# A change to a kernel

A Trainium2 kernel in raw Bass. Each change is traced through the code before it is run; then its result is given, and at the end why.

## The inputs

From the reference program:

~~~python
D_MODEL = 1024
BATCH = 1
SEQ = 512
DEPTH = 2
N_A_LAYERS = DEPTH // 2
N_B_LAYERS = DEPTH - N_A_LAYERS
EPS = 1e-6
A_HEADS = 8
A_DK = 128
A_DV = 256
A_QK_W = A_HEADS * A_DK
A_V_W = A_HEADS * A_DV
A_CONV_CH = 2 * A_QK_W + A_V_W
A_IN_W = A_CONV_CH + A_V_W + 2 * A_HEADS
CONV_W = 4
CHUNK = 64
B_Q_HEADS = 32
B_KV_HEADS = 4
B_GROUP = B_Q_HEADS // B_KV_HEADS
B_HD = 64
B_W = B_Q_HEADS * B_HD
B_KV_W = B_KV_HEADS * B_HD
WINDOW = 128
BLOCK = 128
N_BUCKETS = 32
MAX_DIST = 128
N_MIXERS = 2
POOL_WINDOWS = (2, 4, 8, 16)
N_POOL_GROUPS = len(POOL_WINDOWS)
POOL_GROUP_DIM = D_MODEL // N_POOL_GROUPS
CONV_KERNEL = 31
D_FF = ((8 * D_MODEL // 3 + 255) // 256) * 256
RMS_EPS = 1e-6
LN_EPS = 1e-5
FFN_RESIDUAL_WEIGHT = 0.5
N_POOL_LAYERS = len(range(0, DEPTH, N_MIXERS))
N_CONV_LAYERS = len(range(1, DEPTH, N_MIXERS))
_drawn_inputs = setup_inputs
def setup_inputs(seed=0):
    out = dict(first_inputs(seed))
    for name, value in second_inputs(seed + 1).items():
        if name != "x":
            out[name + "_2"] = value
    return out
def setup_inputs(seed=0):
    import zlib
    import numpy as np
    out = dict(_drawn_inputs(seed))
    spreads = {}
    factors = {'a_norm': 2.756,
     'a_o_gain': 4.891,
     'kv_norm': 8.0,
     'k_gain': 8.0,
     'b_norm': 8.0,
     'b_q_gain': 8.0,
     'b_sinks': 64.0,
     'pool_b_2': 200.0,
     'conv_b_pw1_2': 200.0,
     'conv_b_dw_2': 200.0,
     'conv_ln_b_2': 200.0,
     'conv_b_pw2_2': 200.0,
     'norm_g_2': 8.0,
     'ffn_w_in_2': 4.272,
     'ffn_w_out_2': 4.262,
     'pool_w_2': 2.956,
     'pool_scale_2': 32.184,
     'conv_w_pw1_2': 35.339,
     'conv_w_dw_2': 35.662,
     'conv_ln_g_2': 64.0,
     'conv_w_pw2_2': 26.998}
    for name, (base, spread) in spreads.items():
        noise = np.random.default_rng([zlib.crc32(name.encode()), seed]).standard_normal(out[name].shape)
        drawn = base * np.exp(spread * noise) if base else spread * noise
        out[name] = __import__('jax').numpy.asarray(drawn.astype(out[name].dtype))
    for name, factor in factors.items():
        out[name] = (out[name] * factor).astype(out[name].dtype)
    return out
~~~

## The kernel

This version passes the check below. Parts that the changes do not touch are left out, as marked.

~~~python
import math
from contextlib import ExitStack
import numpy as np
import concourse.bass as bass
from concourse import mybir
F32 = mybir.dt.float32
F32R = mybir.dt.float32r
ACT = mybir.ActivationFunctionType
ALU = mybir.AluOpType
P = 128
D = 1024
T = 512
KC = D // P
TC = T // P
A_HEADS, A_DK, A_DV, TAPS = 8, 128, 256, 4
# ... lines 16 to 19 left out
B_HEADS, B_KV, B_HD = 32, 4, 64
# ... lines 21 to 35 left out
A_TILES = "IIII" + A_BODY * (A_PAIRS - 1) + "IIOO"
# ... lines 37 to 40 left out
T_KV = len(A_TILES)
T_B = T_KV + 2
T_FF = [len(TILES)]
# ... lines 44 to 57 left out
CHUNK_CREDIT, SPLIT_CREDIT, IN_CREDIT, OUT_CREDIT = 1, 2, 4, 8
def chunks_before(t):
    return sum(CHUNKS[k] for k in TILES[:t])
def in_before(t):
    return 2 * TILES[:t].count("I")
# ... lines 63 to 66 left out
def at(f, t, i, period):
    return f(t) if i is None else i * (f(t + period) - f(t)) + f(t)
# ... lines 69 to 73 left out
    def begin(self, eng, done=0):
        if done < self.n:
            eng.sem_inc(self.sem, self.n - done)
        self.next = -done
    def done(self, name, ins):
        assert self.names[self.next % self.n] == name, (name, self.names[self.next % self.n])
        self.next += 1
        ins.then_inc(self.sem, 1)
    def wait(self, eng, name, i=0):
        eng.wait_ge(self.sem, i * self.n + (self.n + self.pos[name] + 1))
    def before(self, eng, name, i=0):
        eng.wait_ge(self.sem, i * self.n + (self.pos[name] + 1))
# ... lines 86 to 93 left out
PARAMS = {}
# ... lines 95 to 108 left out
def build(nc, x, a_norm, a_w_in, a_conv, a_A_log, a_dt_bias, a_o_gain, a_w_out, kv_norm, w_kv,
# ... lines 110 to 113 left out
    with ctx:
# ... lines 115 to 124 left out
        a_hi = sb("a_hi", [P, 2, 2, T], F32R)
# ... lines 126 to 128 left out
        ones = sb("ones", [P, P])
# ... lines 130 to 135 left out
        eps = sb("eps", [P, 4])
# ... lines 137 to 161 left out
            qkv = sb("qkv", [P, 8, T], into=s)
            qn = sb("qn", [P, 2, T], into=s)
            square = sb("square", [P, 4, T], into=s)
# ... lines 165 to 175 left out
            z_gate = sb("z_gate", [P, 4, T], into=s)
# ... lines 177 to 182 left out
        o_out = v_beta[:].rearrange("p a c v -> p (a c v)").rearrange("p (n t) -> p n t", t=T)
        with ExitStack() as s:
# ... lines 185 to 189 left out
            head_ones = sb("head_ones", [P, P], into=s)
# ... lines 191 to 193 left out
            q_sq = sb("q_sq", [P, 2, T], into=s)
# ... lines 195 to 199 left out
            zb_gate = sb("zb_gate", [P, 2, 2, T], into=s)
# ... lines 201 to 229 left out
        ps = ctx.enter_context(nc.psum_tensor("ps", [P, 8, T], F32))
# ... lines 231 to 234 left out
        in_free = sem("in_free")
        out_free = sem("out_free")
        pair_ready = sem("pair_ready")
        a_hi_ready = sem("a_hi_ready")
# ... lines 239 to 249 left out
        kv_h_read = sem("kv_h_read")
# ... lines 251 to 261 left out
        def col(name, k):
            c = PARAMS[name] + k
            return cols[:, c:c + 1]
# ... lines 265 to 273 left out
        def round_tile(act, t, i=None, period=0):
            act.wait_ge(raw_loaded[t % 2], at(lambda u: 16 * (u // 2 + 1), t, i, period))
            if t >= 2 or i is not None:
                act.wait_ge(chunk_done, at(lambda u: chunks_before(u - 1) + CHUNK_CREDIT, t, i, period))
            nc.scalar.activation(w_hi[:, t % 2], w_raw[:, t % 2], ACT.Copy).then_inc(hi_done, 1)
        def split_tile(dve, t, i=None, period=0):
            dve.wait_ge(hi_done, at(lambda u: u + 1, t, i, period))
            nc.vector.tensor_tensor(w_lo[:, t % 2], w_raw[:, t % 2], w_hi[:, t % 2].bitcast(F32),
                                    ALU.subtract).then_inc(lo_done, 1)
        def arriving(pe, h_from, wh, wl, banks, read=None, behind={}):
# ... lines 284 to 296 left out
        def products(dst, terms):
            for k, (wh, wl, xh, xl) in enumerate(terms):
                last = k == len(terms) - 1
# ... lines 300 to 303 left out
        def pe_tile(pe, t, i=None, period=0, h_from=None, all_free=False, between=None, read=None, behind={}):
            kind, slot = TILES[t], t % 2
            pe.wait_ge(lo_done, at(lambda u: u + 1 + SPLIT_CREDIT, t, i, period))
            wh, wl = w_hi[:, slot], w_lo[:, slot]
            if kind == "I":
                bank = 2 * ((in_before(t) // 2) % 2)
                pe.wait_ge(in_free, at(in_before, t, i, period) + (IN_CREDIT if all_free else IN_CREDIT - 2))
                if h_from is not None:
                    arriving(pe, h_from, wh, wl, (bank, bank + 1), read, behind)
                    return
                for c in range(2):
                    terms = []
                    for k in range(KC):
                        w = slice(k * 256 + c * P, k * 256 + c * P + P)
                        terms.append((wh[:, w], wl[:, w], h_hi[:, k], h_lo[:, k]))
                    products(ps[:, bank + c], terms).then_inc(chunk_done, 1)
                    if c == 0 and between is not None:
                        between()
            else:
                pe.wait_ge(pair_ready, at(lambda u: pairs_before(u) + 1, t, i, period))
                buf = pairs_before(t) % 2
                for n in range(8):
                    pe.wait_ge(out_free, at(out_before, t, i, period) + (n - 4 + OUT_CREDIT + 1))
                    terms = []
                    for k in range(2):
                        w = slice(k * D + n * P, k * D + n * P + P)
                        terms.append((wh[:, w], wl[:, w], a_hi[:, buf, k], a_lo[:, buf, k]))
                    products(ps[:, 4 + n % 4], terms).then_inc(chunk_done, 1)
# ... lines 332 to 346 left out
        def in_all_free(eng, t, i=None, period=0):
            eng.wait_ge(in_free, at(in_before, t, i, period) + IN_CREDIT)
# ... lines 349 to 360 left out
        def pe_sums(pe, m, t, bank=6):
            out_all_free(pe, t)
            pe.wait_ge(total_ready, m + 1 if m < LN_STAT else m)
            for c in range(TC):
                ins = nc.tensor.matmul(ps[:, bank, c:c + 1], n_sum[:, c * P:c * P + P], ones[:, 0:1], start=True, stop=True)
            ins.then_inc(stat_ready, 1)
# ... lines 367 to 369 left out
        def pe_spread(pe, m):
            pe.wait_ge(wide_ready, SPREAD.index(m) + 1)
            for c in range(TC):
                ins = nc.tensor.matmul(ps[:, 7, c * P:c * P + P], n_rb[:, c * P:c * P + P], ident[:],
                                       start=True, stop=True)
            ins.then_inc(bcast_ready, 1)
        def act_root(act, m, e=0, bank=6):
# ... lines 377 to 380 left out
            nc.scalar.activation(tok[:, 0:4], ps[:, bank, 0:4], ACT.Sqrt, bias=eps[:, e:e + 1],
                                 scale=1.0 / D).then_inc(root_ready, 1)
# ... lines 383 to 434 left out
        def act_h(act, q, after={}):
            for n in range(KC):
                act.wait_ge(hf_ready, 8 * SCALED.index(q) + n + 1)
                nc.scalar.activation(h_hi[:, n], n_h[:, n % 2], ACT.Copy).then_inc(h_hi_ready, 1)
                if n in after:
                    after[n]()
        def act_gained(act, m, q, t, gain, last=None):
            for n in range(KC):
                out_added(act, t, n)
                nc.scalar.activation(h_hi[:, n], xT[:, n], ACT.Copy, scale=col(*gain(n))).then_inc(h_hi_ready, 1)
                if n == KC - 1 and last is not None:
                    round_tile(act, last)
                if n >= 2:
                    act.wait_ge(sum_ready, 7 * m + n - 1)
                else:
                    act.wait_ge(stat_ready, m)
                nc.scalar.activation(n_sq[:, n % 2], xT[:, n], ACT.Square).then_inc(sq_ready, 1)
# ... lines 452 to 472 left out
        heads = (0, 1)
# ... lines 474 to 477 left out
        gates_act = Marks(sem("gates_act"), ["abc", "beta", "abs", "exp", "ln", "alog", "grow", "brow", "cum", "kdec", "last"])
        gates_pe = Marks(sem("gates_pe"), ["abT", "ab", "cum", "total", "grow", "brow"])
        a_pe = Marks(sem("a_pe"), [f"ss{c}" for c in (2, 3, 0, 1)]
# ... lines 481 to 489 left out
        a_act = Marks(sem("a_act"), [f"sq{c}" for c in (2, 3, 0, 1)] + [f"ln{c}" for c in (2, 3, 0, 1)]
                      + [f"rs{c}" for c in (2, 3, 0, 1)]
                      + [f"eg{a}" for a in heads] + [f"d{a}" for a in heads]
# ... lines 493 to 500 stand in the diff
                      + ["P3", "vb00", "vb01", "U3", "T3", "P4", "vb10", "vb11", "U4", "T4"]
                      + ["P5", "U5", "P6", "U6"]
# ... lines 503 to 505 left out
        a_gp = Marks(sem("a_gp"), [f"msk{a}" for a in heads] + ["zero"] + [f"osum{a}" for a in heads])
        QKV = range(8)
        n_act = Marks(sem("n_act"), [f"silu{c}" for c in QKV])
        n_dve = Marks(sem("n_dve"), [f"cv{c + u}{j}" for c in QKV[::2] for j in range(TAPS) for u in range(2)])
        def a_tile_at(k, i):
            if isinstance(i, int) and i == A_PAIRS - 1 and k >= 6:
                return T_KV - 8 + k, None, 0
            return 4 + k, i, NA
        def last_pair(i):
            return isinstance(i, int) and i == A_PAIRS - 1
# ... lines 516 to 553 left out
        def act_decays(act):
            g = gate
            for u, row in enumerate(("grow", "brow")):
                gates_pe.wait(act, row)
                gates_act.done(row, nc.scalar.activation(k_dec[0:A_HEADS, u], ps[0:A_HEADS, 4 + u], ACT.Copy))
            gates_dve.wait(act, "neg")
            cum = ps[:, 6, 0:32].rearrange("p (c h) -> p c h", h=8)
            tot = ps[:, 6, 32:64].rearrange("p (c h) -> p c h", h=8)
            gates_act.done("cum", nc.scalar.activation(g["beta_exp"][:], cum, ACT.Exp))
            gates_act.done("kdec", nc.scalar.activation(g["k_decay"][:], g["t3"][:], ACT.Exp))
            gates_act.done("last", nc.scalar.activation(g["last"][:], tot, ACT.Exp))
        def dve_gates(dve):
# ... lines 566 to 584 left out
            gates_act.wait(dve, "ln")
# ... lines 586 to 600 left out
            gates_dve.done("be", v.tensor_tensor(g["beta_exp"][:], g["beta_exp"][:], g["beta"][:], ALU.mult))
# ... lines 602 to 605 left out
        def pe_filler(pe, tiles, i=None, period=0, h_from=None):
            def parts():
                for u in tiles:
# ... lines 609 to 615 stand in the diff
                        continue
                    for c in range(2):
                        pe.wait_ge(in_free, at(in_before, u, i, period) + (c - 1 + IN_CREDIT))
# ... lines 619 to 646 left out
        def pe_a(pe, i):
            mm, tr = nc.tensor.matmul, nc.tensor.transpose
# ... lines 649 to 654 left out
            for c in (2, 3, 0, 1):
                a_act.wait(pe, f"sq{c}", i)
# ... lines 657 to 663 left out
            for a in heads:
# ... lines 665 to 667 left out
                a_pe.done(f"qk{a}", ins)
            fill(2)
            for a in heads:
# ... lines 671 to 678 stand in the diff
                    n_act.before(pe, "silu7", i)
# ... lines 680 to 710 stand in the diff
                       start=True, stop=True)
# ... lines 712 to 728 stand in the diff
            a_pe.done("X6", ins)
            fill(2)
# ... lines 731 to 735 left out
            for c in range(TC):
                for a in heads:
                    b = ps[:, 4 + a, 0:A_DV]
                    if c:
                        a_dve.wait(pe, f"S{c - 1}{a}", i)
                        a_act.wait(pe, f"nw{a}", i)
                    ins = mm(b, v(inv_T, a, c), v_beta[:, a, c], start=True, stop=c == 0)
# ... lines 743 to 749 stand in the diff
                        a_act.wait(pe, "nw1", i)
                    for d in range(2):
# ... lines 752 to 754 left out
                        ins = mm(b, v_new[:, a, d * P:d * P + P], v(qk_T, a, c), start=c == 0, stop=True)
                    a_pe.done(f"o{c}{a}", ins)
                if c < TC - 1:
# ... lines 758 to 768 stand in the diff
        def act_take_q(act, c, i):
            if isinstance(i, int) and i < 0:
# ... lines 771 to 774 left out
            if c >= 2:
                n_dve.wait(act, f"cv{c - 2}{TAPS - 1}", i)
            elif not isinstance(i, int):
                n_dve.before(act, f"cv{c + 6}{TAPS - 1}", i)
            nc.scalar.activation(conv_in[:, c % 2, TAPS - 1:], ps[:, c % 2], ACT.Copy).then_inc(in_free, 1)
        def act_silu(act, c, i):
            n_dve.wait(act, f"cv{c}{TAPS - 1}", i)
            n_act.done(f"silu{c}", nc.scalar.activation(qkv[:, c], qkv[:, c], ACT.Silu))
        def act_a_first(act):
# ... lines 784 to 787 left out
            round_tile(act, 2)
            act_gates(act)
# ... lines 790 to 822 stand in the diff
            rounded(1)
            for c in (2, 3, 0, 1):
                a_pe.wait(act, f"ss{c}", i)
                e, scale = (1, 1.0 / A_DK) if c < 2 else (2, 1.0 / 64)
                a_act.done(f"ln{c}", fn(square[:, c], ps[:, (6, 7, 4, 5)[c]], ACT.Ln, bias=eps[:, e:e + 1], scale=scale))
            for c in (2, 3, 0, 1):
                a_act.wait(act, f"ln{c}", i)
# ... lines 830 to 833 left out
            for a in heads:
                a_gp.wait(act, f"msk{a}", i)
                for c in range(TC):
# ... lines 837 to 847 stand in the diff
            a_dve.wait(act, "T4", i)
            for n in range(2):
                ins = fn(pairs_of(hinv[ROWS[n]], 64)[:, :, n * BK:n * BK + BK], pairs_of(binv[ROWS[n]], BK), ACT.Copy)
# ... lines 851 to 856 left out
            for a in heads:
                a_pe.wait(act, f"nw{a}", i)
                a_act.done(f"nw{a}", fn(neg_wT[:, a], ps[:, 2 + a], ACT.Copy, scale=-1.0))
            for c in range(TC):
                for a in heads:
                    a_pe.wait(act, f"vn{c}{a}", i)
                    if c:
                        a_pe.wait(act, f"sn{c - 1}{a}", i)
                    a_act.done(f"vn{c}{a}", fn(v_new[:, a], ps[:, 4 + a, 0:A_DV], ACT.Copy))
# ... lines 866 to 871 stand in the diff
                a_pe.wait(act, f"o{TC - 1}{a}", i)
                for d in range(2):
                    a_act.done(f"os{a}{d}", fn(square[:, 2 * a + d], ps[:, (2, 3, 6, 7)[2 * a + d]], ACT.Square))
            take(4)
            for a in heads:
                a_pe.wait(act, f"os{a}", i)
                a_act.done(f"oln{a}", fn(square[:, 2 * a + 1], ps[:, 4 + a], ACT.Ln, bias=eps[:, 0:1], scale=1.0 / A_DV))
            for a in heads:
                a_act.wait(act, f"oln{a}", i)
# ... lines 881 to 906 stand in the diff
                dve.wait_ge(a_hi_ready, at(lambda u: 2 * pairs_before(u), t, i, period) + (d + 1))
                ins = nc.vector.tensor_tensor(a_lo[:, buf, d], src[:, d], a_hi[:, buf, d].bitcast(F32), ALU.subtract)
            ins.then_inc(pair_ready, 1)
        def dve_tap(dve, c, j, i, n=None):
            v = nc.vector
            if j == 0:
# ... lines 913 to 916 left out
                dve.wait_ge(in_free, at(in_before, t, r, period) + (2 + IN_CREDIT))
            w = (0, 8)[c == 2] if c < 4 else 16 + c - 4
            step = 2 if c < 4 else 4
            for u in range(2):
# ... lines 921 to 926 left out
                else:
                    n_dve.wait(dve, f"cv{c + u}{j - 1}", i)
                    ins = v.scalar_tensor_tensor(dst, src, tap, dst, ALU.mult, ALU.add)
                n_dve.done(f"cv{c + u}{j}", ins)
        def dve_a_first(dve):
            def convolved(c):
                for j in range(TAPS):
                    dve_tap(dve, c, j, -1, 0)
# ... lines 935 to 947 left out
        def dve_a(dve, i):
            v = nc.vector
            last = last_pair(i)
            def convolved(c):
                if not last:
                    for j in range(TAPS):
                        dve_tap(dve, c, j, i)
# ... lines 955 to 962 stand in the diff
            for c in (2, 3, 0, 1):
                a_act.wait(dve, f"rs{c}", i)
                dst = qn[:, c] if c < 2 else qkv[:, c]
# ... lines 966 to 968 left out
            for a in heads:
                a_act.wait(dve, f"d{a}", i)
                a_dve.done(f"db{a}", v.tensor_tensor(lower_T[:, a], decay[:, a], b_wide[:, a], ALU.mult))
                a_dve.wait(dve, f"db{a}", i)
                a_pe.wait(dve, f"kk{a}", i)
                a_dve.done(f"lt{a}", v.tensor_tensor(lower_T[:, a], lower_T[:, a], ps[:, 4 + a], ALU.mult))
            def queries(a):
                a_pe.wait(dve, f"qk{a}", i)
                a_dve.done(f"qk{a}", v.tensor_tensor(qk_T[:, a], decay[:, a], ps[:, 6 + a], ALU.mult))
                a_dve.done(f"qd{a}", v.tensor_tensor(qn[:, a], qn[:, a], expg[:, a], ALU.mult))
            def keys(a):
                wide = lambda name, n: gate_col(name, i, a).to_broadcast([P, TC, n])
                a_pe.wait(dve, f"kt{a}", i)
# ... lines 982 to 984 left out
            def values(d):
                for a in heads:
                    a_pe.wait(dve, f"vt{a}{d}", i)
# ... lines 988 to 1002 left out
            for l in lv:
                a_pe.wait(dve, f"A{l}", i)
# ... lines 1005 to 1011 left out
                a_pe.wait(dve, f"X{l}", i)
# ... lines 1013 to 1019 left out
            a_pe.wait(dve, "A5", i)
            a_dve.done("P5", v.tensor_copy(bprod, ps[:, 4, 0:8 * BK]))
            a_pe.wait(dve, "X5", i)
            a_gp.wait(dve, "zero", i)
# ... lines 1024 to 1028 left out
            lo, hi = slice(0, 2 * BK), slice(2 * BK, P)
            a_pe.wait(dve, "A6", i)
            a_dve.done("P6", v.tensor_copy(hprod[hi], ps[hi, 4]))
# ... lines 1032 to 1038 stand in the diff
                    if c == 0:
                        ins = v.tensor_copy(state[:, a], ps[:, 4 + a, A_DV:])
                    else:
# ... lines 1042 to 1068 stand in the diff
                    dve_tap(dve, 6, n, i)
            if not last:
                split_tile(dve, 4 + NA, i, NA)
# ... lines 1072 to 1077 left out
        kv_pe = Marks(sem("kv_pe"), ["ss", "rb0", "rb1", "kt", "vt", "kr0", "kr1", "kr2", "kr3", "vr"])
# ... lines 1079 to 1086 left out
        b_dve = Marks(sem("b_dve"), [f"{x}{pp}" for pp in range(2) for x in
# ... lines 1088 to 1092 left out
        q_pe = Marks(sem("q_pe"), [f"{x}{pp}" for pp in range(2) for x in ("ss0", "ss1")])
        q_act = Marks(sem("q_act"), [f"{x}{pp}" for pp in range(2) for x in ("sq0", "sq1", "ln0", "ln1", "rq0", "rq1")])
# ... lines 1095 to 1101 stand in the diff
                    for q in blocks:
# ... lines 1103 to 1109 stand in the diff
            fill(16)
            for c in range(2):
# ... lines 1112 to 1116 left out
            for name, first, bank in (("kt", 0, 6), ("vt", 2, 2)):
                if first == 0:
                    kv_dve.wait(pe, "n1")
                for q in blocks:
                    for c in range(2):
# ... lines 1122 to 1130 stand in the diff
                             k_tok[:, q, j].rearrange("p u d -> p (u d)"), flip[:], start=True, stop=True)
                kv_pe.done(f"kr{j}", ins)
            for q in blocks:
                o = (q % 2) * 256
                ins = mm(ps[:, 6 + q // 2, o:o + 256], flip[:], v_tok[:, q], start=True, stop=True)
            kv_pe.done("vr", ins)
# ... lines 1137 to 1143 stand in the diff
            round_tile(act, T_B)
            for c in range(2):
                act.wait_ge(in_free, in_before(T_KV) + c + 1 + IN_CREDIT)
                kv_act.done(f"sq{c}", fn(kv_sq[:, c], kvf[:, c], ACT.Square))
# ... lines 1148 to 1170 stand in the diff
            v = nc.vector
            kv_dve.done("zeros", v.memset(head_ones[:], 0.0))
# ... lines 1173 to 1178 left out
            def taken(c):
                wait_chunk(dve, T_KV + c // 2, c % 2)
                v.tensor_tensor(kvf[:, c], ps[:, c], n_rstd[:], ALU.mult).then_inc(in_free, 1)
# ... lines 1182 to 1199 left out
            kv_pe.wait(dve, "kt")
            for u in range(2):
# ... lines 1202 to 1225 stand in the diff
            last = last_step(j, pp)
            fill = (lambda n: None) if last else pe_filler(pe, (T_B + 2 + 3 * pp, T_B + 3 + 3 * pp), j, NB)
            def scores(b):
                if b == 0:
                    if pp:
                        q_dve.wait(pe, "nq10", j)
# ... lines 1232 to 1234 left out
                else:
                    b_dve.wait(pe, f"add{b - 1}{pp}", j)
# ... lines 1237 to 1242 left out
            def turn(b):
                b_dve.wait(pe, f"pn{b}{pp}", j)
                if b:
                    b_act.wait(pe, f"pc{b - 1}{pp}", j)
                    if b > 1:
                        b_dve.wait(pe, f"pd{b - 1}{pp}", j)
# ... lines 1249 to 1293 left out
        def act_q_take(act, c, t, i, j, pp):
            wait_chunk(act, t, c, i, NB)
            q_act.done(f"sq{c}{pp}", nc.scalar.activation(q_sq[:, c], ps[:, c], ACT.Square))
            nc.scalar.activation(q_cur[:, 1 - pp, c], ps[:, c], ACT.Copy).then_inc(in_free, 1)
# ... lines 1298 to 1307 stand in the diff
        def act_group(act, j):
            if not isinstance(j, int) or j:
                b_pe.wait(act, "pv31", j - 1)
            b_act.done("kc1", nc.scalar.activation(
                k_cur[:], k_rev[:, bass.ds(j, 1), :].rearrange("p o t -> p (o t)"), ACT.Copy))
            b_act.done("vc1", nc.scalar.activation(
                v_cur[:], v_rev[:, :, bass.ds(j, 1), :].rearrange("p q o d -> p q (o d)"), ACT.Copy))
        def act_b(act, j, pp):
            fn = nc.scalar.activation
            t = T_B + 2 + 3 * pp
            last = last_step(j, pp)
            m = lambda name, ins: b_act.done(f"{name}{pp}", ins)
            def exps(b):
                b_dve.wait(act, f"neg{b}{pp}", j)
# ... lines 1322 to 1325 left out
                b_dve.wait(act, f"sd{b}{pp}", j)
# ... lines 1327 to 1339 left out
            if not last:
                act_q_take(act, 1, t, j, j, pp)
            copy(2)
# ... lines 1343 to 1357 stand in the diff
            for c in range(2):
                q_act.wait(dve, f"rq{c}{pp}", j)
                q = q_cur[:, 1 - pp, c]
                q_dve.done(f"nq{c}{pp}", nc.vector.scalar_tensor_tensor(q, q, col("q_gain", 0), q_sq[:, c],
                                                                        ALU.mult, ALU.mult))
        def dve_b(dve, j, pp):
            v = nc.vector
            t = T_B + 2 + 3 * pp
            last = last_step(j, pp)
            m = lambda name, ins: b_dve.done(f"{name}{pp}", ins)
            own = lambda name: b_dve.wait(dve, f"{name}{pp}", j)
# ... lines 1369 to 1409 left out
            copy(2)
            norms(3)
# ... lines 1412 to 1418 stand in the diff
                z = zb_gate[:, pp, c].rearrange("p (k b q) -> p k b q", k=2, b=2)
# ... lines 1420 to 1425 stand in the diff
                add_chunks(dve, t_out, range(0, 2), i, NB)
                split_tile(dve, t + 3, j, NB)
# ... lines 1428 to 1442 left out
        def ff_silu(act, t, c, i=None):
            act.wait_ge(in_free, at(in_before, t, i, 6) + (c + 1 + IN_CREDIT))
            nc.scalar.activation(f_gate[:, c], f_gate[:, c], ACT.Silu).then_inc(f_silu, 1)
# ... lines 1446 to 1454 left out
        def ff_round(act, f, t, i=None):
            for c in range(2):
                act.wait_ge(in_free, at(in_before, t, i, 6) + (c + 3 + IN_CREDIT))
# ... lines 1458 to 1570 left out
        def pe_pool(pe, q):
            mm = nc.tensor.matmul
# ... lines 1573 to 1694 left out
        def act_glu(act, base, i=None):
# ... lines 1696 to 1698 left out
            for c in range(2):
                wait_chunk(act, t + 1, c, i, NC)
                act.wait_ge(in_free, at(in_before, t, i, NC) + (2 * c - 2 + IN_CREDIT))
                bias = (col("pw1_b", KC + base + c) if i is None
# ... lines 1703 to 1710 left out
        def act_conv(act, m):
# ... lines 1712 to 1719 left out
            def silu(n):
                ln_dve.wait(act, f"n{n}")
                ln_act.done(f"s{n}", nc.scalar.activation(dw_y[:, n], dw_y[:, n], ACT.Silu, bias=col("ln_b", n),
                                                          scale=col("ln_g", n)))
            def rounded(n):
                ln_act.wait(act, f"s{n}")
                buf = pairs_before(T_PW2 + n // 2) % 2
                nc.scalar.activation(a_hi[:, buf, n % 2], dw_y[:, n], ACT.Copy).then_inc(a_hi_ready, 1)
# ... lines 1728 to 1742 left out
        def dve_glu(dve, base, i=None):
            v, t = nc.vector, T_PW1 + base
            for c in range(2):
# ... lines 1746 to 1749 left out
                bias = col("pw1_b", n) if i is None else cols[:, bass.ds(i * 2 + (PARAMS["pw1_b"] + n), 1)]
# ... lines 1751 to 1753 left out
        def dve_taps(dve, i=None, t=None):
# ... lines 1755 to 1762 left out
            before = KC // 2 - 1
# ... lines 1764 to 1778 left out
        def dve_taps_add(dve, i=None):
            for c in range(2):
                y = dw_y[:, KC - 2 + c:KC - 1 + c] if i is None else dw_y[:, bass.ds(i * 2 + c, 1)]
                done = DW_STEPS - 1 + c
                before = KC // 2 - 1
# ... lines 1784 to 1931 left out
        def gp_a(pool, i):
# ... lines 1933 to 1936 left out
            a_gp.wait(pool, "msk1", i)
            a_act.wait(pool, "eg1", i)
            same = ident[:].rearrange("p (o q) -> p o q", o=1).to_broadcast([P, 2 * TC, P])
            nc.gpsimd.tensor_tensor(pairs_of(inv_T[:].rearrange("p a t -> p (a t)"), P), same, same, ALU.subtract)
            a_act.wait(pool, "d1", i)
            corner = ident[ROWS[0], 0:BK].rearrange("p (o q) -> p o q", o=1).to_broadcast([BK, 8, BK])
            a_gp.done("zero", nc.gpsimd.tensor_tensor(pairs_of(hinv[ROWS[0]], 64)[:, :, BK:2 * BK], corner, corner, ALU.subtract))
            if not last_pair(i):
# ... lines 1945 to 1950 stand in the diff
        def pe_setup(pe):
            pe.sem_inc(chunk_done, CHUNK_CREDIT)
# ... lines 1953 to 1964 left out
        def act_setup(act):
            act.sem_inc(in_free, IN_CREDIT)
# ... lines 1967 to 2022 left out
        T_A_END, T_B_END = T_KV, T_FF[0]
# ... lines 2024 to 2027 left out
        def gain_of(name, first=0):
            return lambda n: (name, first + n)
# ... lines 2030 to 2121 left out
        def _(act):
# ... lines 2123 to 2126 left out
            nc.scalar.activation(wab_hi[:], wab_raw[:], ACT.Copy).then_inc(wab_round, 1)
# ... lines 2128 to 2131 left out
            a_act.begin(act)
            act_a_first(act)
            act.wait_ge(rel_stored, 16)
# ... lines 2135 to 2141 stand in the diff
            with act.Fori(0, B_KV - 1) as j:
                for pp in range(2):
# ... lines 2144 to 2250 left out
~~~

## The check

Each version is built for the chip and then run in the instruction-level simulator with its race detector on. The run must end, and the outputs must be finite and agree with the reference within bounds. A version can fail by a data race, a semaphore race, a deadlock, NaN or inf, wrong values, a read of memory that it has not written, or a refusal by the build. The simulator fills memory that was never written with NaN and refuses most reads of bytes that still belong to an earlier tile.

## Change 1, to the kernel above

~~~diff
--- before.py
+++ after.py
@@ -493,8 +493,7 @@
                       + ["blocks", "dg"]
                       + [f"nw{a}" for a in heads] + [f"vn{c}{a}" for c in range(TC) for a in heads]
                       + [f"os{a}{d}" for a in heads for d in range(2)] + [f"oln{a}" for a in heads]
-                      + [f"ors{a}" for a in heads]
-                      + [f"z{c}" for c in range(4)])
+                      + [f"ors{a}" for a in heads])
         a_dve = Marks(sem("a_dve"), [f"nrm{c}" for c in (2, 3, 0, 1)]
                       + [f"{x}{a}" for a in heads for x in ("db", "lt")] + ["u0", "u1", "T0", "qk0", "qd0"]
                       + ["P1", "qk1", "qd1", "U1", "T1", "kb0", "kd0", "P2", "kb1", "kd1", "U2", "T2"]
@@ -609,7 +608,7 @@
                     pe.wait_ge(lo_done, at(lambda w: w + 1 + SPLIT_CREDIT, u, i, period))
                     wh, wl = w_hi[:, u % 2], w_lo[:, u % 2]
                     if h_from is not None and u == tiles[0]:
-                        pe.wait_ge(in_free, in_before(u) + IN_CREDIT)
+                        pe.wait_ge(in_free, in_before(u) + IN_CREDIT - 2)
                         arriving(pe, h_from, wh, wl, (0, 1))
                         for _ in range(2 * KC):
                             yield
@@ -671,8 +670,10 @@
                 for c in range(TC):
                     ins = tr(pb(2 + a, c), v(qkv, 2 + a, c), ident[:])
                 a_pe.done(f"kt{a}", ins)
-            fill(2)
+            fill(1 if last_pair(i) else 2)
             combos = [(4 * a + c, a, c) for a in heads for c in range(TC)]
+            def over():
+                fill(0 if last_pair(i) else 1)
             def turn_values(d):
                 for a in heads:
                     a_dve.wait(pe, f"vb{d - 1}{a}" if d else f"kd{a}", i)
@@ -680,31 +681,36 @@
                     for c in range(TC):
                         ins = tr(pb(2 + a, c), v(qkv, 4 + d + 2 * a, c), ident[:])
                     a_pe.done(f"vt{a}{d}", ins)
+            ahead = 1 if last_pair(i) else 2
             for l in lv:
+                fill(ahead)
                 a_dve.wait(pe, f"T{l - 1}", i)
-                fill(3)
+                over()
                 for k, a, c in combos:
                     for n, r in enumerate(ROWS):
                         ins = mm(small_block(ps[r, 4], k), lower_T[r, a, c * P + n * BK:c * P + n * BK + BK],
                                  small_block(binv[r], k), start=True, stop=True)
                 a_pe.done(f"A{l}", ins)
+                fill(ahead)
                 a_dve.wait(pe, f"P{l}", i)
-                fill(3)
+                over()
                 for k, a, c in combos:
                     for r in ROWS:
                         ins = mm(small_block(ps[r, 5], k), small_block(bprod[r], k), small_block(binv_T[r], k), start=True, stop=True)
                 a_pe.done(f"X{l}", ins)
                 if l in (2, 3):
                     turn_values(l - 2)
+            fill(ahead)
             a_dve.wait(pe, "T4", i)
-            fill(3)
+            over()
             for k, a, c in combos:
                 for n in (0, 2):
                     ins = mm(small_block(ps[ROWS[n + 1], 4], k), lower_T[ROWS[n], a, c * P + (n + 1) * BK:c * P + (n + 2) * BK],
                              small_block(binv[ROWS[n]], k), start=True, stop=True)
             a_pe.done("A5", ins)
+            fill(ahead)
             a_dve.wait(pe, "P5", i)
-            fill(3)
+            over()
             for k, a, c in combos:
                 for n in (0, 2):
                     mm(small_block(ps[ROWS[n], 5], k), small_block(bprod[ROWS[n + 1]], k), small_block(binv_T[ROWS[n + 1]], k),
@@ -712,17 +718,19 @@
                 ins = mm(small_block(ps[ROWS[1], 5], 8 + k), small_block(binv_T[ROWS[1]], k), small_block(bprod[ROWS[1]], k),
                          start=True, stop=True)
             a_pe.done("X5", ins)
+            fill(ahead + 1)
             a_dve.wait(pe, "U5", i)
             a_act.wait(pe, "blocks", i)
-            fill(3)
+            over()
             lo, hi = slice(0, 2 * BK), slice(2 * BK, P)
             for k, a, c in combos:
                 ins = mm(ps[hi, 4, k * 64:k * 64 + 64], lower_T[lo, a, c * P + 64:c * P + P],
                          hinv[lo, k * 64:k * 64 + 64], start=True, stop=True)
             a_pe.done("A6", ins)
+            fill(ahead)
             a_dve.wait(pe, "P6", i)
             a_act.wait(pe, "dg", i)
-            fill(3)
+            over()
             for k, a, c in combos:
                 ins = mm(ps[lo, 5, k * 64:k * 64 + 64], hprod[hi, k * 64:k * 64 + 64],
                          inv_T[hi, a, c * P + 64:c * P + P], start=True, stop=True)
@@ -743,7 +751,7 @@
                     if c:
                         ins = mm(b, v(neg_wT, a, c), state[:, a], start=False, stop=True)
                     a_pe.done(f"vn{c}{a}", ins)
-                fill(2)
+                fill(ahead)
                 for a in heads:
                     a_act.wait(pe, f"vn{c}{a}", i)
                     if c == 0:
@@ -758,11 +766,17 @@
                     for a in heads:
                         ins = mm(ps[:, 4 + a, A_DV:2 * A_DV], v(k_dec, a, c), v_new[:, a], start=True, stop=True)
                         a_pe.done(f"sn{c}{a}", ins)
-                fill(2)
+                fill(ahead)
             fill(6)
             for a in heads:
-                a_gp.wait(pe, f"osum{a}", i)
-                a_pe.done(f"os{a}", mm(ps[:, 4 + a], ones[:], square[:, 2 * a], start=True, stop=True))
+                if last_pair(i):
+                    a_act.wait(pe, f"os{a}1", i)
+                    mm(ps[:, 4 + a], ones[:], square[:, 2 * a], start=True, stop=False)
+                    ins = mm(ps[:, 4 + a], ones[:], square[:, 2 * a + 1], start=False, stop=True)
+                else:
+                    a_gp.wait(pe, f"osum{a}", i)
+                    ins = mm(ps[:, 4 + a], ones[:], square[:, 2 * a], start=True, stop=True)
+                a_pe.done(f"os{a}", ins)
             fill()
             for k in (6, 7):
                 pe_tile(pe, *a_tile_at(k, i))
@@ -790,33 +804,31 @@
             for c in (2, 3):
                 act_take_q(act, c, -1)
             round_tile(act, 3)
-            act_decays(act)
             for c in (0, 1):
                 act_silu(act, c, -1)
             for c in (4, 5):
                 act_take_q(act, c, -1)
+            act_decays(act)
             round_tile(act, 4)
             for c in (2, 3):
                 act_silu(act, c, -1)
             for c in (6, 7):
                 act_take_q(act, c, -1)
-            for c in range(4, 8):
-                act_silu(act, c, -1)
         def act_a(act, i):
             fn = nc.scalar.activation
             last = last_pair(i)
             def take_z(c):
                 t, r, period = a_tile_at(c // 2, i)
                 wait_chunk(act, t, c % 2, r, period)
-                fn(z_gate[:, c], ps[:, c % 2], ACT.Copy).then_inc(in_free, 1)
+                fn(z_gate[:, c], ps[:, c % 2], ACT.Silu).then_inc(in_free, 1)
             def take(c):
                 if not last:
                     act_take_q(act, c, i)
             def rounded(k):
                 if not last or k <= 1:
                     round_tile(act, *a_tile_at(k, i))
-                elif k in (2, 3):
-                    round_tile(act, T_KV - 4 + k)
+                elif k in (2, 5):
+                    round_tile(act, T_KV - 2 if k == 2 else T_KV - 1)
             for c in (2, 3, 0, 1):
                 n_act.before(act, f"silu{c}", i)
                 a_act.done(f"sq{c}", fn(square[:, c], qkv[:, c], ACT.Square))
@@ -837,11 +849,15 @@
                     ins = fn(decay[:, a, c * P:c * P + P], masked[:, a, c * P:c * P + P], ACT.Exp,
                              bias=gate["neg_cum"][:, c, bass.ds(i * 2 + a, 1)])
                 a_act.done(f"d{a}", ins)
+            for c in range(4, 8):
+                n_dve.before(act, f"cv{c}{TAPS - 1}", i)
+                n_act.done(f"silu{c}", fn(qkv[:, c], qkv[:, c], ACT.Silu))
             take_z(0)
             take_z(1)
             rounded(2)
             take_z(2)
-            take_z(3)
+            if not last:
+                take_z(3)
             rounded(3)
             take(0)
             a_gp.wait(act, "zero", i)
@@ -866,6 +882,8 @@
                 if c == 0:
                     take(2)
                 elif c == 2:
+                    if last:
+                        take_z(3)
                     take(3)
                     rounded(5)
             for a in heads:
@@ -881,26 +899,20 @@
                 a_act.done(f"ors{a}", fn(square[:, 2 * a + 1], square[:, 2 * a + 1], ACT.Exp, scale=-0.5))
             take(5)
             rounded(6)
-            for c in range(4):
-                a_act.done(f"z{c}", fn(z_gate[:, c], z_gate[:, c], ACT.Silu))
-            if not last:
-                for c in range(4):
-                    act_silu(act, c, i)
             for a in heads:
                 for d in range(2):
                     a_dve.wait(act, f"gt{a}{d}", i)
                     fn(a_hi[:, a, d], z_gate[:, 2 * a + d], ACT.Copy).then_inc(a_hi_ready, 1)
+            if not last:
+                for c in range(4):
+                    act_silu(act, c, i)
+            rounded(7)
             take(6)
             take(7)
-            rounded(7)
             if last:
                 round_tile(act, T_KV)
             else:
-                act_silu(act, 4, i)
-                act_silu(act, 5, i)
                 round_tile(act, 4 + NA, i, NA)
-                for c in (6, 7):
-                    act_silu(act, c, i)
         def dve_pair(dve, t, src, i=None, period=0):
             buf = pairs_before(t) % 2
             for d in range(2):
@@ -955,8 +967,8 @@
             def split(k):
                 if not last or k <= 1:
                     split_tile(dve, *a_tile_at(k, i))
-                elif k in (2, 3):
-                    split_tile(dve, T_KV - 4 + k)
+                elif k in (2, 5):
+                    split_tile(dve, T_KV - 2 if k == 2 else T_KV - 1)
             a_pe.before(dve, "o31", i)
             split(1)
             mask8 = lambda l, r=slice(0, P): block_mask[r, l:l + 1, :].to_broadcast([r.stop - r.start, 8, BK])
@@ -1032,7 +1044,6 @@
             a_pe.wait(dve, "X6", i)
             a_dve.done("U6", v.tensor_scalar(tiles_of(inv_T[lo], 2, 64), pairs_of(ps[lo, 5], 64), -1.0, None, ALU.mult))
             convolved(0)
-            split(4)
             for c in range(TC - 1):
                 for a in heads:
                     a_pe.wait(dve, f"sn{c}{a}", i)
@@ -1042,27 +1053,32 @@
                         decayed = gate["last"][:, c, bass.ds(i * 2 + a, 1)]
                         ins = v.scalar_tensor_tensor(state[:, a], state[:, a], decayed, ps[:, 4 + a, A_DV:], ALU.mult, ALU.add)
                     a_dve.done(f"S{c}{a}", ins)
+                if c == 0:
+                    split(4)
             convolved(2)
             split(5)
-            convolved(4)
-            split(6)
+            for a in heads:
+                t, r, period = a_tile_at(a, i)
+                for d in range(2):
+                    dve.wait_ge(in_free, at(in_before, t, r, period) + (d + 1 + IN_CREDIT))
+                    a_act.wait(dve, f"os{a}{d}", i)
+                    a_dve.done(f"og{a}{d}", v.scalar_tensor_tensor(
+                        o_out[:, 2 * a + d], ps[:, (2, 3, 6, 7)[2 * a + d]], col("o_gain", d), z_gate[:, 2 * a + d],
+                        ALU.mult, ALU.mult))
             for a in heads:
                 a_act.wait(dve, f"ors{a}", i)
                 for d in range(2):
-                    a_dve.done(f"og{a}{d}", v.scalar_tensor_tensor(
-                        o_out[:, 2 * a + d], ps[:, (2, 3, 6, 7)[2 * a + d]], col("o_gain", d), square[:, 2 * a + 1],
-                        ALU.mult, ALU.mult))
+                    c = 2 * a + d
+                    a_dve.wait(dve, f"og{a}{d}", i)
+                    a_dve.done(f"gt{a}{d}", v.tensor_tensor(z_gate[:, c], o_out[:, c], square[:, 2 * a + 1], ALU.mult))
+            split(6)
             for a in heads:
-                for d in range(2):
-                    c = 2 * a + d
-                    a_act.wait(dve, f"z{c}", i)
-                    a_dve.wait(dve, f"og{a}{d}", i)
-                    a_dve.done(f"gt{a}{d}", v.tensor_tensor(z_gate[:, c], z_gate[:, c], o_out[:, c], ALU.mult))
                 t, r, period = a_tile_at(6 + a, i)
                 dve_pair(dve, t, z_gate[:, 2 * a:2 * a + 2], r, period)
-            split(7)
+            convolved(4)
             t, r, period = a_tile_at(6, i)
             add_chunks(dve, t, range(0, 4), r, period)
+            split(7)
             for n in range(4):
                 add_chunks(dve, t, (4 + n,), r, period)
                 if not last:
@@ -1095,7 +1111,7 @@
         q_dve = Marks(sem("q_dve"), [f"{x}{pp}" for pp in range(2) for x in ("nq0", "nq1")])
         def pe_kv(pe):
             mm, tr = nc.tensor.matmul, nc.tensor.transpose
-            pe_tile(pe, T_KV, h_from=8, behind={4: lambda: pe_sums(pe, 1, T_KV), 6: lambda: pe_spread(pe, 1)})
+            pe_tile(pe, T_KV, h_from=8, behind={6: lambda: pe_sums(pe, 1, T_KV)})
             def key_sums():
                 for c in range(2):
                     kv_act.wait(pe, f"sq{c}")
@@ -1103,7 +1119,7 @@
                         o = 2 * (4 * c + q)
                         ins = mm(ps[:, 4, o:o + 2], kv_sq[:, c, q * P:q * P + P], half_ones[:], start=True, stop=True)
                 kv_pe.done("ss", ins)
-            pe_tile(pe, T_KV + 1, h_from=8, read=kv_h_read, behind={3: key_sums})
+            pe_tile(pe, T_KV + 1, h_from=8, read=kv_h_read, behind={0: lambda: pe_spread(pe, 1), 4: key_sums})
             q_pe.begin(pe, 2)
             b_pe.begin(pe)
             fill = pe_filler(pe, (T_B, T_B + 1), h_from=8 * 2)
@@ -1122,9 +1138,11 @@
                         o = ((q % 2) * 2 + c) * P
                         ins = tr(ps[:, bank + q // 2, o:o + P], kvf[:, first + c, q * P:q * P + P], ident[:])
                 kv_pe.done(name, ins)
+            pe_q_squares(pe, -1, 1, 4)
             fill(4)
             kv_dve.wait(pe, "kt1")
             kv_act.wait(pe, "vt")
+            q_act.wait(pe, "ln11", -1)
             for j in range(B_KV):
                 for q in blocks:
                     ins = mm(ps[:, 2 + j, (3 - q) * P:(4 - q) * P],
@@ -1137,7 +1155,6 @@
             fill(4)
             kv_act.wait(pe, "kr3")
             kv_dve.wait(pe, "vr")
-            pe_q_squares(pe, -1, 1)
             fill()
         def act_kv(act):
             fn = nc.scalar.activation
@@ -1148,23 +1165,23 @@
             def key_root():
                 kv_pe.wait(act, "ss")
                 kv_act.done("root", fn(tok[:, 0:16], ps[:, 4, 0:16], ACT.Sqrt, bias=eps[:, 0:1], scale=1.0 / B_HD))
-            act_h(act, 2, after={3: key_root})
+            act_h(act, 2, after={4: key_root})
             round_tile(act, T_B + 1)
             q_act.begin(act, 6)
             b_act.begin(act, 2)
             for c in range(2):
                 act_q_take(act, c, T_B, None, -1, 1)
+            round_tile(act, T_B + 2)
             kv_pe.wait(act, "vt")
             kv_act.done("vt", fn(v_tok[:].rearrange("p q c -> p (q c)"),
                                  ps[:, 2:4].rearrange("p k t -> p (k t)"), ACT.Copy))
+            act_q_root(act, -1, 1, 4)
             for j in range(B_KV):
                 kv_pe.wait(act, f"kr{j}")
                 kv_act.done(f"kr{j}", fn(k_rev[:, j], ps[:, 2 + j], ACT.Copy, scale=B_HD ** -0.5))
             kv_dve.wait(act, "vr")
             kv_act.wait(act, "kr0")
             act_group(act, 0)
-            act_q_root(act, -1, 1)
-            round_tile(act, T_B + 2)
             for c in range(2):
                 act_z_take(act, c, T_B + 1, None, 1)
         def dve_kv(dve):
@@ -1202,24 +1219,24 @@
                 kv_dve.done(f"kt{u}", v.tensor_copy(
                     k_tok[:, :, :, u, :].rearrange("p q j d -> p (q j) d"),
                     ps[:, 6:8].rearrange("p k t -> p (k t)").rearrange("p (n d) -> p n d", d=B_HD)))
+            q_dve.begin(dve, 2)
+            b_dve.begin(dve)
+            split_tile(dve, T_B + 2)
+            dve_q_scale(dve, -1, 1)
             kv_pe.wait(dve, "vr")
             kv_dve.done("vr", v.tensor_copy(v_rev[:].rearrange("p q j d -> p (q j d)"),
                                             ps[:, 6:8].rearrange("p k t -> p (k t)")))
-            q_dve.begin(dve, 2)
-            b_dve.begin(dve)
-            dve_q_scale(dve, -1, 1)
-            split_tile(dve, T_B + 2)
         def width(b):
             return P if b == 0 else 2 * P
         def b_out_tile(j, pp):
             return (T_B + 4 + 3 * pp, j) if pp == 0 or not last_step(j, pp) else (T_FF[0] - 1, None)
         def last_step(j, pp):
             return isinstance(j, int) and 2 * j + pp == B_STEPS - 1
-        def pe_q_squares(pe, j, pp):
+        def pe_q_squares(pe, j, pp, bank=2):
             b_dve.wait(pe, f"add3{pp}", j)
             for c in range(2):
                 q_act.wait(pe, f"sq{c}{pp}", j)
-                q_pe.done(f"ss{c}{pp}", nc.tensor.matmul(ps[:, 2 + c], head_ones[:], q_sq[:, c], start=True, stop=True))
+                q_pe.done(f"ss{c}{pp}", nc.tensor.matmul(ps[:, bank + c], head_ones[:], q_sq[:, c], start=True, stop=True))
         def pe_b(pe, j, pp):
             mm, tr = nc.tensor.matmul, nc.tensor.transpose
             m = lambda name, ins: b_pe.done(f"{name}{pp}", ins)
@@ -1298,10 +1315,12 @@
         def act_z_take(act, c, t, i, pp):
             wait_chunk(act, t, c, i, NB)
             nc.scalar.activation(zb_gate[:, 1 - pp, c], ps[:, c], ACT.Silu).then_inc(in_free, 1)
-        def act_q_root(act, j, pp):
+        def act_q_root(act, j, pp, bank=2, meanwhile=None):
             for c in range(2):
                 q_pe.wait(act, f"ss{c}{pp}", j)
-                q_act.done(f"ln{c}{pp}", nc.scalar.activation(q_sq[:, c], ps[:, 2 + c], ACT.Ln, bias=eps[:, 0:1], scale=1.0 / B_HD))
+                q_act.done(f"ln{c}{pp}", nc.scalar.activation(q_sq[:, c], ps[:, bank + c], ACT.Ln, bias=eps[:, 0:1], scale=1.0 / B_HD))
+            if meanwhile is not None:
+                meanwhile()
             for c in range(2):
                 q_act.wait(act, f"ln{c}{pp}", j)
                 q_act.done(f"rq{c}{pp}", nc.scalar.activation(q_sq[:, c], q_sq[:, c], ACT.Exp, scale=-0.5))
@@ -1343,15 +1362,17 @@
             if not last:
                 round_tile(act, t + 2, j, NB)
             copy(3)
-            if not last:
-                act_q_root(act, j, pp)
+            def operand():
+                for c in range(2):
+                    b_dve.wait(act, f"gt{c}{pp}", j)
+                    fn(a_hi[:, pp, c], zb_gate[:, pp, c], ACT.Copy).then_inc(a_hi_ready, 1)
+            if last:
+                operand()
+            else:
+                act_q_root(act, j, pp, meanwhile=operand)
                 act_z_take(act, 0, t + 1, j, pp)
-            if pp == 1 and not last:
-                act_group(act, j + 1)
-            for c in range(2):
-                b_dve.wait(act, f"gt{c}{pp}", j)
-                fn(a_hi[:, pp, c], zb_gate[:, pp, c], ACT.Copy).then_inc(a_hi_ready, 1)
-            if not last:
+                if pp == 1:
+                    act_group(act, j + 1)
                 act_z_take(act, 1, t + 1, j, pp)
                 round_tile(act, t + 3, j, NB)
         def dve_q_scale(dve, j, pp):
@@ -1412,7 +1433,6 @@
             copy(3)
             if not last:
                 split_tile(dve, t + 2, j, NB)
-                dve_q_scale(dve, j, pp)
             b_pe.wait(dve, f"pv3{pp}", j)
             for c in range(2):
                 o = ps[:, 6:8].rearrange("p k (b c q) -> p c k b q", b=2, c=2)[:, c]
@@ -1420,6 +1440,8 @@
                 m(f"gt{c}", v.tensor_tensor(z, z, o, ALU.mult))
             t_out, i = b_out_tile(j, pp)
             dve_pair(dve, t_out, zb_gate[:, pp], i, NB)
+            if not last:
+                dve_q_scale(dve, j, pp)
             if last:
                 dve_gained(dve, 3, gain_of("norm_g", 0), lambda n: add_chunks(dve, t_out, (n,), i, NB))
             else:
@@ -1945,6 +1967,8 @@
                 a_pe.wait(pool, "vn31", i)
                 gp_gate_load(pool, bass.ds(i * 2 + 2, 2))
             for a in heads:
+                if last_pair(i):
+                    break
                 for d in range(2):
                     a_act.wait(pool, f"os{a}{d}", i)
                 a_gp.done(f"osum{a}", nc.gpsimd.tensor_tensor(square[:, 2 * a], square[:, 2 * a], square[:, 2 * a + 1], ALU.add))
@@ -2135,7 +2159,8 @@
             with act.Fori(0, A_PAIRS - 1) as i:
                 act_a(act, i)
             act_a(act, A_PAIRS - 1)
-            act_gained(act, 1, 1, T_A_END - 1, gain_of("kv_norm"), last=T_KV + 1)
+            act_gained(act, 1, 1, T_A_END - 1, gain_of("kv_norm"))
+            round_tile(act, T_KV + 1)
             act_root(act, 1)
             kv_act.begin(act)
             act_kv(act)
~~~

### Trace

1. The hunks in order.
- Marks `a_act` loses `z{c}`.
- `pe_filler` waits on `in_free` with two fewer credits.
- `pe_a` splits its fills around the waits, and the last pair sums squares on the PE.
- `act_a_first` delays `act_decays` and drops silu4 to silu7.
- `act_a` applies Silu in `take_z`, moves the silus, and rounds the last O tiles at k = 2 and 5.
- `dve_a` reorders `og`, `gt`, splits and `convolved(4)`.
- `pe_kv`, `act_kv` and `dve_kv` move the spread, key sums and q squares (banks 4 and 5).
- `act_b` and `dve_b` reorder the operand copy and q scale.
- `gp_a` skips `osum` for the last pair.
- The main ACT stream rounds T_KV+1 after `act_gained`.

2. Does any `done` break its name order? `a_act` runs sq, ln, rs, eg, d, blocks, dg, nw, vn, os, oln, ors, and no `z{c}` remains to be marked or awaited. `og` for all (a, d) still precedes `gt` for all. `n_act` marks silu0..3 in the prologue; each body marks 4..7 and then 0..3, and the last marks 4..7. Modulo 8 the sequence is unbroken. `q_act`, `b_act` and `kv_act` keep their internal orders, so no assertion fires.

3. Are silu4..7 available where used? In trip i, ACT waits `n_dve.before(cv{c}3, i)`, the previous trip's convolution, then marks silu c. `n_act.before(pe, "silu7", i)` needs 8i+8. At i=0 that is 8: four marks from the prologue and four from this body. The value transposes are behind it. DVE reaches cv7 without needing these silus on the printed lines. Closed.

4. Is the gated output ordered? `take_z` writes `z_gate[:, c]` and increments `in_free`. DVE waits in_before(t)+d+1+8 for tile a, exactly chunk 2a+d, and `os{a}{d}` for the PSUM bank. `gt` waits `ors{a}` and its own `og`, satisfying the Vector page's warning that same-engine read-after-write needs a semaphore. `o_out` overlays `v_beta`, whose last PE readers precede `o3{a}` and therefore `os`. O tiles write banks 4 to 7 only after `pair_ready`, which follows `og`, `gt` and the `a_hi` copies on in-order engines. Closed.

5. Does the square sum on the PE lose a wait? It waits `os{a}1`, covering both squares of head a on ACT, and accumulates two matmuls with start on the first only. The second half of `square` is overwritten by `oln`, behind `a_pe.wait(act, "os{a}")`. GpSimd makes no mark in the last pair and nobody awaits one there.

6. Can the last pair starve ACT? ACT needs chunk 2 before `blocks`, and PE waits for `blocks` before A6. Taking one part per k term, as the 16 yields per tile in the other branch suggest, chunk 2 needs 24 parts. Printed fills up to that wait are 2, 1, 2 for each of four levels, 1, 1 and 2, which is 15. Lines 649 to 663 come earlier in `pe_a`, and lines 619 to 646 define what a part is; both are left out. Chunk 3 was moved behind c == 2, in line with a slower supply. The count cannot be finished from the printed lines, so no cycle is shown.

7. Can the last O tiles be rounded as scheduled? k=2 rounds T_KV-2 after T_KV-4's chunks, which take_z(1) has already awaited. k=5 rounds T_KV-1 after T_KV-3's chunks, following take_z(3). DVE's splits use the same k values, so `hi_done` order matches.

8. Does the tail of `dve_a` make a cycle? ACT does rounded(6), the `a_hi` copies after `gt`, silu0..3, rounded(7), then take(6), which needs cv4. DVE does split(6), the pairs, `convolved(4)`, adds, split(7). `convolved(4)` needs take(4) and take(5), which ACT did earlier. No edge points backwards.

9. Does delaying `act_decays` block the prologue? ACT now first needs cv2 and cv3 for take(4) and take(5). DVE's "be" comes after "cum", which `act_decays` writes. A cycle exists only if `dve_a_first` waits for "cum" before `convolved(2)`; lines 935 to 947 are left out. This stays an open risk.

10. Is the weaker filler wait enough? Tile T_B writes banks 0 and 1. T_KV held those, and in_before(T_B)+6 means its two chunks are taken; T_KV+1 holds 2 and 3. "vt" then writes banks 2 and 3 and reads kvf[2:4] behind `n1`, waited before "kt". Whether `taken(2)` and `taken(3)` precede n1 lies in lines 1182 to 1199, left out. `n1` needs PE work issued after the 16 parts, so it is late; no printed line contradicts the order.

11. Do q squares on banks 4 and 5 collide? Key sums in bank 4 are read by root, which ACT issues before its later h parts, and PE has consumed all those through fill(16). kr2 and kr3 reuse banks 4 and 5, and `q_act.wait(pe, "ln11", -1)` covers both Ln reads in ACT order. PE waits on `b_dve` begin, which DVE issues before `dve_q_scale`, so there is no cycle: PE squares, ACT Ln and Exp, DVE scale, PE kr, DVE vr.

12. Does moving the spread hurt T_KV+1? The spread at place 0 feeds `n_rstd`, then `taken`, then sq, and key sums at place 4 come after it. Root at h part 4 waits for sums that need no later h part. Consistent.

13. In `act_b`, the operand copy waits for `gt`, which waits for pv3; `dve_q_scale` now follows `dve_pair` and needs rq, issued after the copy. Ln is already done, so the chain runs forward.

14. No certain fault is met. The riskiest printed access is the reuse of banks 4 and 5 for the q squares, closed by the `ln11` wait. The remaining doubt is deadlock in steps 6 and 9, where the deciding lines are left out. The forecast is a pass.

Verdict before the run: it passes the check (chance of passing: 69 in 100).

### Result

The version failed with a semaphore race.

~~~text
SemaphoreRace: PE (I-9258) waits for semaphore $105 in_free >= 57, which can be met by DVE (I-4288) (incremented it to 55), DVE (I-4290) (incremented it to 56), Activation (I-1806) (incremented it to 57) and also by DVE (I-4288) (incremented it to 55), Activation (I-1806) (incremented it to 57), Activation (I-1809) (incremented it to 58): on hardware the wait may pass after either.
~~~

## Trying a fix

`IN_CREDIT` is 4 and 24 input tiles precede `T_KV`, so `in_before(T_KV)` is 48. The printed `taken` then brings `in_free` to 53 through 56 on DVE, and the two `act_q_take` calls for `T_B` bring it to 57 and 58. PE's 57 is the filler's wait for `T_B + 1` at c = 0: 54 - 1 + 4. Change 1 lowered the first filler wait from 56 to 54, so PE may finish `T_B`, and ACT may take both chunks, before DVE's increment to 56. One DVE and two ACT increments then also make 57. Step 10 checked only the banks. It is enough here that ACT's increments follow DVE's last one. `in_all_free(act, T_B)` before the takes supplies that and keeps PE's early start; the other new `in_free` waits, in `dve_a`, count ACT alone.

~~~diff
--- before.py
+++ after.py
@@ -1170,4 +1170,5 @@
             q_act.begin(act, 6)
             b_act.begin(act, 2)
+            in_all_free(act, T_B)
             for c in range(2):
                 act_q_take(act, c, T_B, None, -1, 1)
~~~

ACT waits for 52 + 4 = 56 before it adds 57 and 58, so both follow all DVE increments and PE's 57 has one meaning. A cycle is unlikely: before the change PE waited for the same 56 ahead of `T_B`, so `taken` cannot need `T_B`, and the order inside `dve_kv` up to there is unchanged. No storage is added. The remaining risk is a second fault among the moved q squares, roots and operand copies. Chance of passing: 78 in 100.

The patched version passed the check.

The run confirms that `in_all_free(act, T_B)` removes the race without a new deadlock in the simulator; the patched version was not run on a chip. The patch adds real order, so it cures the reported race. It gives up the overlap of ACT's two takes of `T_B` with DVE's last takes, while PE's start at 54 stays. The pass does not prove each moved hunk alone. The try's count of 24 input tiles rests on `A_BODY` and `A_PAIRS`, which are left out; the message's 55, 56 and 57 agree with it.

## Why change 1 failed

The race detector's rule: an increment that a `>=` wait did not count is safe when it is ordered after the wait, or after the increments that the wait counted; it races when it is ordered after neither and can help to meet the wait in place of one of them. Before the change PE's wait for all earlier takes stood ahead of T_B's products. ACT's takes wait for those chunks, so they followed all of DVE's.

On a chip this wait still seems harmless: any three of the four increments, each engine's in order, include ACT's first take, which frees bank 0. `act_z_take` reading `ps[:, c]` shows T_B+1 uses banks 0 and 1. The message says only that the wait may pass after either. No chip run.

The trace in hindsight. Step 10 went wrong. It wrote the threshold as `in_before(T_B)+6`, but `IN_CREDIT` is 4 (8 is `OUT_CREDIT`), so the wait is for `in_before(T_B)+2`, which does mean that T_KV's two chunks are taken. The slip did not decide the forecast: the step asked whether the banks were free: "Is the weaker filler wait enough?". It assumed that a wait strong enough for the banks needs no more, and never asked which engines increment `in_free` next. The printed lines showed it: `taken` and `act_q_take` both end in `.then_inc(in_free, 1)`, on different engines. Evaluating the filler's next wait would have exposed two ways to reach it.

Step 14 then named banks 4 and 5 as the riskiest access and put the remaining doubt on deadlock in steps 6 and 9. The patched version leaves both places unaltered and passes, so no deadlock occurs there in the simulator. Step 6's total of 15 recounts correctly. Step 5's last sentence holds only for `osum{a}`: in the last pair `gp_a` still marks `zero`, and ACT and DVE await it. Step 4 has the same slip as step 10, `in_before(t)+d+1+8` for a wait of `in_before(t)+d+1+4`; its conclusion, that the wait covers exactly chunk 2a+d, stands.

To carry over. When a wait on a counting semaphore incremented by two or more engines is loosened, list the increments that can now overlap, and check every later threshold on that semaphore for more than one set of increments that reaches it, even where the buffer is free.
